# A change to a kernel

A Trainium2 kernel in raw Bass. Each change is traced through the code before it is run; then its result is given, and at the end why.

## The inputs

From the reference program:

~~~python
D_MODEL = 1024
BATCH = 1
SEQ = 256
DEPTH = 2
GRID_W = 64
CTX_LEN = 256
N_MIXERS = 3
D_FF = 4 * D_MODEL
DEEPNORM_ALPHA = (2 * DEPTH) ** 0.25
DEEPNORM_BETA = (8 * DEPTH) ** -0.25
LN_EPS = 1e-5
RMS_EPS = 1e-6
GLA_HEADS = 4
GLA_DK = D_MODEL // 2
GLA_DV = D_MODEL
GLA_HK = GLA_DK // GLA_HEADS
GLA_HV = GLA_DV // GLA_HEADS
GLA_RANK = 16
GLA_GATE_NORM = 16.0
GLA_CHUNK = 64
GLA_IN = 2 * GLA_DK + 2 * GLA_DV + 2 * GLA_RANK
SSD_DI = 2 * D_MODEL
SSD_HEADDIM = 64
SSD_HEADS = SSD_DI // SSD_HEADDIM
SSD_GROUPS = 8
SSD_REP = SSD_HEADS // SSD_GROUPS
SSD_STATE = 128
SSD_CONV = 5
SSD_CHUNK = 64
SSD_GN = SSD_GROUPS * SSD_STATE
SSD_CONV_DIM = SSD_DI + 2 * SSD_GN
SSD_IN = SSD_DI + SSD_CONV_DIM + 2 * SSD_HEADS
HY_ORDER = 2
HY_SHORT = 3
HY_EMB = 33
HY_FW = 64
HY_DECAY_TARGET = 1e-2
HY_FAST_DECAY = 0.3
HY_SLOW_DECAY = 1.5
HY_FILTER_GAIN = 0.05
HEAD_DIM = 64
N_SLOTS = D_MODEL // HEAD_DIM
CONV_CH = D_MODEL // 2
CONV_W = 3
NA_HEADS = N_SLOTS // 2
NA_ROWS = 8
def setup_inputs(seed=0):
    out = dict(first_inputs(seed))
    for name, value in second_inputs(seed + 1).items():
        if name != "x":
            out[name + "_2"] = value
    return out
def setup_inputs(seed=0):
    import zlib
    import numpy as np
    out = dict(_drawn_inputs(seed))
    spreads = {}
    factors = {'gla_b_a2': 3.145,
     'gla_norm': 6.79,
     'ssd_conv_b': 6.527,
     'ssd_d': 5.824,
     'ssd_norm': 6.71,
     'ev_q_g_2': 8.0,
     'ev_k_g_2': 8.0,
     'ev_rpb_2': 8.0,
     'od_cq_g_2': 8.0,
     'od_ck_g_2': 8.0,
     'od_sink_2': 8.0,
     'od_dq_g_2': 8.0,
     'od_dk_g_2': 8.0,
     'od_lam_q2_2': 8.0,
     'od_lam_k2_2': 8.0,
     'od_subln_g_2': 4.792}
    for name, (base, spread) in spreads.items():
        noise = np.random.default_rng([zlib.crc32(name.encode()), seed]).standard_normal(out[name].shape)
        drawn = base * np.exp(spread * noise) if base else spread * noise
        out[name] = jnp.asarray(drawn.astype(out[name].dtype))
    for name, factor in factors.items():
        out[name] = (out[name] * factor).astype(out[name].dtype)
    return out
~~~

## The kernel

This version passes the check below. Parts that the changes do not touch are left out, as marked.

~~~python
from contextlib import ExitStack
import itertools
import math
import numpy as np
import concourse.bass as bass
from concourse import mybir
F32 = mybir.dt.float32
ALU = mybir.AluOpType
ACT = mybir.ActivationFunctionType
AX = mybir.AxisListType
P = 128
EXP_LN = "natural_log_exp_and_others"
D = 1024
KD = D // P
LAT = 256
CTX = 256
TOK = LAT + CTX
# ... lines 18 to 68 left out
    def given(self):
        self.made += 1
        return self.sem, 1
# ... lines 72 to 83 left out
    def wait(self, n=None):
        self.eng.wait_ge(self.sem, self.n if n is None else n)
class Banks:
    def __init__(self, banks, full, free):
        self.banks, self.full_sem, self.free_sem, self.base = banks, full, free, 0
# ... lines 89 to 91 left out
    def empty(self, pe, i):
        g = self.base + i
        if g >= self.count:
            pe.wait_ge(self.free_sem[g % self.count], g // self.count)
        return self.banks[g % self.count]
    def full(self, eng, i):
        eng.wait_ge(self.full_sem, self.base + i + 1)
        return self.banks[(self.base + i) % self.count]
    def freed(self, eng, i):
        g = self.base + i
        eng.wait_ge(self.free_sem[g % self.count], g // self.count + 1)
    def release(self, eng, i):
        eng.drain().then_inc(*self.free(i))
    def free(self, i):
        return self.free_sem[(self.base + i) % self.count], 1
class Weights:
    def __init__(self, slots, landed):
        self.slots, self.landed, self.plan, self.done = slots, landed, [], []
        self.dmas = [0] * SLOTS
    def block(self, pe, pieces, kt):
        n = len(self.plan)
        self.plan.append((pieces, kt))
        self.dmas[n % SLOTS] += len(pieces)
        pe.wait_ge(self.landed[n % SLOTS], 16 * self.dmas[n % SLOTS])
        return self.view(n)
    def reserve(self, sem, count):
        n = len(self.plan)
        self.plan.append(([], KD))
        self.done.append((sem, count))
        return self.slots[n % SLOTS]
    def arrived(self, eng, n):
        count = sum(len(self.plan[m][0]) for m in range(n % SLOTS, n + 1, SLOTS))
        eng.wait_ge(self.landed[n % SLOTS], 16 * count)
        return self.view(n)
# ... lines 126 to 129 left out
    def used(self, sem, count):
        self.done.append((sem, count))
class Ring:
    def __init__(self, landed):
        self.landed, self.dmas = landed, [0] * len(landed)
        self.plan, self.done, self.vacant, self.second_pass = [], [], {}, None
    def lay(self, parts):
        self.parts, self.at = parts, (0, 0)
# ... lines 138 to 141 left out
        self.at = part, off + size
        return self.parts[part][0], self.parts[part][1][:, off:off + size], off, off + size
    def block(self, pe, pieces, kt):
        n = len(self.plan)
        at = self.place(kt * sum(p.shape[-1] for p in pieces))
        self.plan.append((pieces, kt, at))
        self.dmas[n % len(self.landed)] += len(pieces)
        pe.wait_ge(self.landed[n % len(self.landed)], 16 * self.dmas[n % len(self.landed)])
        return self.view(n)
    def view(self, n):
        return self.plan[n][2][1].rearrange("p (k c) -> p k c", k=self.plan[n][1])
    def used(self, sem, count):
        self.done.append((sem, count))
    def overlapped(self, n):
        name, _, a, b = self.plan[n][2]
        return [m for m in range(n) if self.plan[m][2][0] == name and self.plan[m][2][2] < b and a < self.plan[m][2][3]]
    def empty(self, sync, n):
        name = self.plan[n][2][0]
        if not any(self.plan[m][2][0] == name for m in range(n)):
            for sem, count in self.vacant[name]:
                sync.wait_ge(sem, count)
        earlier = self.overlapped(n) + ([n - len(self.landed)] if n >= len(self.landed) else [])
        if earlier:
            sync.wait_ge(*self.done[max(earlier)])
def build(nc, I, out, stop=None):
    ctx = ExitStack()
    with ctx:
        def sb(name, shape):
            return ctx.enter_context(nc.sbuf_tensor(name, shape, F32))
        def sem(name):
            return ctx.enter_context(nc.semaphore(name))
        const = sb("const", [P, C_KEPT])
        hT = sb("hT", [P, KD, TOK])
        uT = sb("uT", [P, KD, TOK])
# ... lines 176 to 192 left out
        full_sem = sem("products")
        free_sem = [sem(f"bank_free{i}") for i in range(NBANK)]
        W = Weights(slots, [sem(f"weights_landed{i}") for i in range(SLOTS)])
        signals = {}
        BLOCKS = 11
        R = Ring([sem(f"rows_landed{i}") for i in range(BLOCKS)])
        def S(name):
            if name not in signals:
                signals[name] = Signal(sem(name))
            return signals[name]
# ... lines 203 to 209 left out
        rows, col = [], {}
# ... lines 211 to 252 left out
        class Stage:
# ... lines 254 to 256 left out
            pooled = False
# ... lines 258 to 260 left out
            def act(self, act, B, ch):
                pass
            def dve(self, dve, B, ch):
                pass
            def pool(self, pool, B, ch):
                pass
# ... lines 267 to 281 left out
        halves = sb("halves", [P, 2, TOK])
# ... lines 283 to 304 left out
        class Start(Stage):
# ... lines 306 to 389 left out
            def block(self, pe, c):
                rows = S("ada_rows")
                w = W.block(pe, [I["ada_w"][:, q * D + 256 * c:q * D + 256 * c + 256] for q in range(2)], KD)
                for k in range(KD):
                    for g in range(4):
                        ins = pe.matmul(ada_rows_bank[32 * g:32 * g + 32, c * P:c * P + P], sT[:, k, :],
                                        w[:, k, g * P:g * P + P], start=(k == 0), stop=(k == KD - 1))
                ins.then_inc(*rows.given())
                W.used(rows.sem, rows.made)
# ... lines 399 to 444 left out
            def dve(self, dve, B, ch):
                dve.memset(sT[:, :, :], 0.0).then_inc(*S("cond_clear").given())
                dve.memset(wa2[0:32, :, :], 0.0).then_inc(*S("wa2_clear").given())
                for eps, c in eps_col.items():
                    dve.memset(c, eps)
                for k in range(KD):
                    bank = B.full(dve, self.X + k)
                    dve.tensor_copy(hT[:, k, :], bank[:, :]).then_inc(*B.free(self.X + k))
                self.copy_vectors(dve, B, self.ROWS, 0)
                B.freed(dve, self.ROWS)
                for c in range(self.BLOCKS):
                    self.modulation(dve, c)
# ... lines 457 to 475 left out
        class AdaGuest:
# ... lines 477 to 508 left out
            def load(self, act, n):
                if self.first + n >= ROOMS:
                    act.wait_ge(guest_summed, self.first + n - ROOMS + 1)
                blk, layer, at, _ = self.items[n]
# ... lines 513 to 521 left out
            def loads(self, act, place):
                if place in self.copy_at:
                    n, _ = self.copy_at[place]
# ... lines 525 to 530 left out
            def sums(self, dve, ch, place):
# ... lines 532 to 550 left out
            def dve(self, dve, ch):
                dve.wait_ge(guest_summed, self.first + self.total)
                for blk, layer, q, ns in self.finish:
                    m, b0 = mods[2 * blk + layer], col[f"ada_b{blk}"] + 48 * layer + 8 * q
                    part = m[:, 8 * q:8 * q + 8, 0:ns]
                    dve_link(ch, dve.tensor_tensor(part, part, bc(VT[:, b0:b0 + 8], ns), ALU.add))
                    ada_finish(dve, ch, blk, layer, (q,), ns)
                dve.drain().then_inc(*S("guest_read").given())
# ... lines 559 to 753 left out
        def feature_major(pe, B, i, w, c0, x, kt, t0, t1, m=P, ready=None):
            bank = B.empty(pe, i)
            for k in range(kt):
                if ready:
                    ready(pe, k)
                ins = pe.matmul(bank[0:m, 0:t1 - t0], w[:, k, c0:c0 + m], x[:, k, t0:t1], start=(k == 0),
                                stop=(k == kt - 1))
                if k == kt - 1:
                    ins.then_inc(full_sem, 1)
# ... lines 763 to 774 left out
        def token_major(pe, B, i, w, c0, c1, x, kt, t):
            bank = B.empty(pe, i)
            for k in range(kt):
                ins = pe.matmul(bank[:, 0:c1 - c0], x[:, k, t * P:t * P + P], w[:, k, c0:c1], start=(k == 0),
                                stop=(k == kt - 1))
            ins.then_inc(full_sem, 1)
# ... lines 781 to 801 left out
            def act(self, act, B, ch):
                if self.norm:
                    self.norm.act_begin(act)
                for k in range(KD):
                    if self.norm:
                        self.norm.act_tile(act, B, k)
                if self.norm:
                    self.norm.act_end(act, B, ch)
# ... lines 810 to 842 left out
        class Tiles:
            def __init__(self, v):
                u, n = v.shape[1] // 2, v.shape[2] // 2
                self.u, self.n = u, n
                self.c11, self.c12 = v[:, 0:u, 0:n], v[:, 0:u, n:2 * n]
                self.c21, self.c22 = v[:, u:2 * u, 0:n], v[:, u:2 * u, n:2 * n]
                self.second = v[:, u:2 * u, :].rearrange("p u (s t) -> p u s t", s=2)
            def part(self, bank):
                return bank[:, 0:self.u * self.n].rearrange("p (u t) -> p u t", u=self.u)
            def both(self, bank):
                return self.part(bank).unsqueeze(2).broadcast_to([P, self.u, 2, self.n])
        class RowTiles(Tiles):
            def __init__(self, v):
                u, n = v.shape[1] // 2, v.shape[2] // 2
                self.u, self.n = u, n
                self.c11, self.c12 = v[:, 0:u, 0:n], v[:, u:2 * u, 0:n]
                self.c21, self.c22 = v[:, 0:u, n:2 * n], v[:, u:2 * u, n:2 * n]
                self.second = v[:, :, n:2 * n].rearrange("p (s u) t -> p u s t", s=2)
        class Seven:
            ORDER = ("11", "12", "S1", "22", "S2", "S4", "S3")
# ... lines 863 to 876 left out
            def order(units):
                first = [(q, name) for q in (0, 1) for name in ("11", "12")]
                return first + [(q, name) for q in range(units) for name in Seven.ORDER if (q, name) not in first]
            def token_sum(self, dve, step):
                made = S("token_sums")
                if step > 1:
                    dve.wait_ge(made.sem, made.made)
                out, a, b = {1: (self.t1, self.x12, self.x11), 2: (self.t2, self.x22, self.t1),
                             4: (self.t4, self.t2, self.x21), 3: (self.t3, self.t2, self.x11)}[step]
                dve.tensor_tensor(out, a, b, ALU.subtract).then_inc(*made.given())
            @staticmethod
            def blocks(w):
                h, c = w.shape[1] // 2, w.shape[2] // 2
                return w[:, 0:h, 0:c], w[:, h:2 * h, 0:c], w[:, 0:h, c:2 * c], w[:, h:2 * h, c:2 * c]
            def product(self, pe, bank, w, name, fresh, streamed=None, rows=False):
# ... lines 892 to 926 left out
            def act(act, B, c, i):
                bank = B.full(act, i)
                act.activation(c.c21, c.part(bank), ACT.Copy).then_inc(*B.free(i))
# ... lines 930 to 954 left out
        class Hidden(Stage):
            joined = True
            pooled = True
# ... lines 958 to 966 left out
            def at(self, q):
                return lambda name: self.index[q, name]
            def made(self, tiles):
                return S("hid_done").sem, self.quads_before + -(-tiles // 4)
            def pe_units(self, pe, B, columns):
                views = {}
                for i, (q, name) in enumerate(self.order):
# ... lines 974 to 980 left out
                    if name == "S3":
                        W.used(full_sem, B.base + i + 1)
# ... lines 983 to 985 left out
            def pool(self, pool, B, ch):
                for q, n in enumerate(self.blocks):
                    Seven.pool(pool, B, W.arrived(pool, n), self.at(q))
# ... lines 989 to 994 left out
        class HiddenRelu2(Hidden):
# ... lines 996 to 1000 left out
            def tiles(self, q):
# ... lines 1002 to 1011 left out
            def act(self, act, B, ch):
                if self.guest:
                    self.guest.begin(act)
                if self.ctx:
                    act.dma_start(self.ctx_row, I["ctx_2"].rearrange("o (t p) d -> p (o t) d", p=P))\
                       .then_inc(S("bias_loads").sem, 16)
                for i, (q, name) in enumerate(self.order):
                    if name == "11":
                        Seven.act(act, B, Tiles(self.tiles(q)), i)
                    if self.guest:
                        self.guest.loads(act, i)
                    if name == "S3":
                        B.freed(act, i)
                        h = self.tiles(q)
                        ch.wait(ch(act.activation(h, h, ACT.Relu)))
                        act.activation(h, h, ACT.Square).then_inc(*S("hid_done").given())
            def dve(self, dve, B, ch):
                self.token_sums(dve, B)
                for i, (q, name) in enumerate(self.order):
                    Seven.dve(dve, B, Tiles(self.tiles(q)), self.at(q), name)
                    if self.guest:
                        self.guest.sums(dve, ch, i)
                if self.ctx:
                    for k in range(KD):
                        bank = B.full(dve, 56 + k)
                        dve.tensor_copy(hT[:, k, LAT:TOK], bank[:, 0:CTX]).then_inc(*B.free(56 + k))
                    S("ctx_in").given()
                    dve.drain().then_inc(S("ctx_in").sem, 1)
        class HiddenSwiglu(Hidden):
# ... lines 1041 to 1048 left out
            def tiles(self, q):
# ... lines 1050 to 1056 left out
            def act(self, act, B, ch):
                if self.guest:
                    self.guest.begin(act)
                for i, (q, name) in enumerate(self.order):
                    if name == "11":
                        if q % 2 and q > 1:
                            act.wait_ge(S("hid_done").sem, self.quads_before + q // 2)
                        Seven.act(act, B, Tiles(self.tiles(q)), i)
                    if self.guest:
                        self.guest.loads(act, i)
                    if name == "S3" and q % 2 == 0:
                        B.freed(act, i)
                        h = self.tiles(q)
                        act.activation(h, h, ACT.Silu).then_inc(*S("silu").given())
                act.preload_act_table_set(EXP_LN)
            def dve(self, dve, B, ch):
                self.token_sums(dve, B)
                for i, (q, name) in enumerate(self.order):
                    Seven.dve(dve, B, Tiles(self.tiles(q)), self.at(q), name)
                    if self.guest:
                        self.guest.sums(dve, ch, i)
                    if name == "S3" and q % 2:
                        dve.wait_ge(*S("silu").taken("dve"))
                        B.freed(dve, i)
                        h = self.tiles(q - 1)
                        dve.tensor_tensor(h, h, self.tiles(q), ALU.mult).then_inc(*S("hid_done").given())
        down_stages = []
        class Down(Stage):
            joined = True
            pooled = True
# ... lines 1087 to 1105 left out
            def at(self, c, u):
                return lambda name: self.index[c, u, name]
            def pe(self, pe, B):
                for i, (c, u, name) in enumerate(self.order):
# ... lines 1110 to 1116 left out
                    if name == "S3":
                        W.used(full_sem, B.base + i + 1)
                self.norm.pe(pe, B)
            def pool(self, pool, B, ch):
                for j, n in enumerate(self.blocks):
                    Seven.pool(pool, B, W.arrived(pool, n), self.at(j // self.NU, j % self.NU))
# ... lines 1123 to 1196 left out
        def heads(v, off, n=P):
# ... lines 1198 to 1207 left out
        class GlaProject(Stage):
            UNITS = {"k": 512, "v0": 1024, "v1": 1536, "g0": 2048, "g1": 2560}
# ... lines 1210 to 1219 left out
            pooled = True
# ... lines 1221 to 1225 left out
            def at(self, u):
                return lambda name: self.index[u, name]
            def pe(self, pe, B):
                w_in = I["gla_w_in"][0]
                for i, (kind, j) in enumerate(self.order):
# ... lines 1231 to 1246 left out
                    if kind == "a":
                        w = W.block(pe, [w_in[:, 3072:3104]], KD)
                        feature_major(pe, B, i, w, 0, uT, KD, 0, TOK, m=32)
                        W.used(full_sem, B.base + i + 1)
                        self.seven = Seven(uT[:, :, :], 0, store=W.reserve(full_sem, B.base + i + 1))
                        continue
                    if j == "11":
                        if kind == "g0":
# ... lines 1255 to 1257 left out
                            W.reserve(full_sem, B.base + self.index["g1", "S3"] + 1)
# ... lines 1259 to 1262 left out
                    if j == "S3":
                        W.used(full_sem, B.base + i + 1)
            def pool(self, pool, B, ch):
                for u, n in zip(self.UNITS, self.blocks):
                    Seven.pool(pool, B, W.arrived(pool, n), self.at(u))
            def act(self, act, B, ch):
                self.guest.begin(act)
                for i, (kind, j) in enumerate(self.order):
                    if kind == "q":
                        act.activation(g_q[:, j, :], B.full(act, i)[:, :], ACT.Copy, scale=float(P) ** -0.5).then_inc(*B.free(i))
                    elif kind == "rows" and j == 1:
                        act.wait_ge(S("loads").sem, 16 * len(stages[0].later_loads()))
                        act.drain().then_inc(*S("ready").given())
# ... lines 1276 to 1303 left out
            def dve(self, dve, B, ch):
                dve.memset(g_a[32:33, :], 1.0)
                for i, (kind, j) in enumerate(self.order):
                    if kind == "rows":
                        Start.copy_vectors(dve, B, i, j)
                        if j == NT - 1:
# ... lines 1310 to 1313 left out
                            dve_link(ch, dve.drain())
                    elif kind == "a":
                        dve.tensor_copy(g_a[0:32, :], B.full(dve, i)[0:32, :]).then_inc(*B.free(i))
                        S("a_rows").given()
                        dve.drain().then_inc(S("a_rows").sem, 1)
                        for step in (1, 2, 4, 3):
                            self.seven.token_sum(dve, step)
                    elif kind == "logit":
# ... lines 1322 to 1325 left out
                        dve.drain().then_inc(*B.free(i))
# ... lines 1327 to 1336 left out
        class GlaScan(Stage):
# ... lines 1338 to 1374 left out
            def decays(act, ch, s):
# ... lines 1376 to 1388 left out
                act.drain().then_inc(*S("cum_free").given())
                S("gla_el").given()
                act.drain().then_inc(S("gla_el").sem, 1)
# ... lines 1392 to 1446 left out
            def act(self, act, B, ch):
                self.decays(act, ch, 1)
                for s, (z, t, n) in enumerate(self.steps):
                    if n < 3:
                        i = self.index["turn", s, 0]
                        bank = B.full(act, i)
                        act.activation(l_kt, bank[:, :].rearrange("p (h t) -> p h t", h=HQ), ACT.Copy).then_inc(*B.free(i))
                    if s - 1 in self.gates:
                        self.square(act, B, s - 1)
                    for b in range(0 if self.second[s] else 2):
                        i = self.index["out", s, b]
                        bank = B.full(act, i)
                        act.activation(g_o[:, 4 * b:4 * b + 4, t * P:t * P + P], bank[:, :].rearrange("p (h t) -> p h t", h=4),
                                       ACT.Copy).then_inc(*B.free(i))
# ... lines 1461 to 1480 left out
            def square(self, act, B, s):
# ... lines 1482 to 1516 left out
            def dve(self, dve, B, ch):
                self.ends(dve, ch, 1)
                for s, (z, t, n) in enumerate(self.steps):
# ... lines 1520 to 1537 left out
                    for b in range(2 if self.second[s] else 0):
                        i = self.index["out", s, b]
                        first = [u for _, u, _ in self.steps].index(t)
# ... lines 1541 to 1556 left out
                    if n < 3:
                        S("gla_s").given()
                        dve.drain().then_inc(S("gla_s").sem, 1)
# ... lines 1560 to 1588 left out
        class Begun:
# ... lines 1590 to 1605 left out
            def finish(self, pe, B):
                self.add(pe, range(self.n), self.k, self.kt)
                W.used(full_sem, B.base + self.n)
        class Ssd(Stage):
# ... lines 1610 to 1612 left out
            def __init__(self, begun):
# ... lines 1614 to 1670 left out
                for ev in order:
                    kind, k, _ = ev
# ... lines 1673 to 1687 left out
            def pe(self, pe, B):
                w_in = I["ssd_w_in"][0]
                w = None
                for ev in self.order:
                    kind, k, j = ev
                    i = self.index.get(ev)
                    if kind == "project":
# ... lines 1695 to 1702 left out
                        if j == 3:
                            W.used(full_sem, B.base + i + 1)
                    if kind == "dt":
# ... lines 1706 to 1712 left out
                        W.used(full_sem, B.base + i + 1)
                    if kind == "z":
                        w_z = W.block(pe, [w_in[:, k * P:k * P + P]], KD)
                        feature_major(pe, B, i, w_z, 0, uT, KD, 0, LAT)
                        W.used(full_sem, B.base + i + 1)
# ... lines 1718 to 1749 left out
                    if kind == "products":
# ... lines 1751 to 1754 left out
                        if t < 2:
                            bank = B.empty(pe, i)
                            for pair in range(2):
                                heads = [(h, bank[64 * (h % 2):64 * (h % 2) + 64, pair * P:pair * P + P])
# ... lines 1759 to 1769 left out
                    if kind == "begin":
                        tiles, k0, k1 = (((0,), 0, 12), ((1,), 0, 12), ((0, 1), 12, 14))[k]
# ... lines 1772 to 1778 left out
            def act(self, act, B, ch):
                ch.wait(ch(act.activation(alog[:, :], alog[:, :], ACT.Exp)))
                for ev in self.order:
                    kind, k, j = ev
                    i = self.index.get(ev)
                    if kind == "project":
# ... lines 1785 to 1787 left out
                        act.activation(s_raw[:, j, 0:n, 2:2 + LAT], bank[:, 0:n * LAT].rearrange("p (s t) -> p s t", s=n),
                                       ACT.Copy).then_inc(*B.free(i))
# ... lines 1790 to 1805 left out
                    if kind == "turn":
                        bank = B.full(act, i)
                        act.activation(s_xb[:, k % 2, j * 384:j * 384 + 384], bank[:, 0:384], ACT.Copy).then_inc(*B.free(i))
                    if kind == "rows":
                        bank = B.full(act, i)
                        ch.wait(ch(act.activation(s_rows, bank[:, 0:P], ACT.Copy)))
                        act.dma_start(cum_rows, s_rows).then_inc(S("rows_kept").sem, 16)
                        act.drain().then_inc(*B.free(i))
# ... lines 1814 to 1840 left out
                        act.wait_ge(S("squares").sem, S("squares").made)
# ... lines 1842 to 1847 left out
            def dve(self, dve, B, ch):
                dve.memset(arena[:, 9088:9088 + 4 * 2 * PADW], 0.0).then_inc(*S("padded").given())
                for ev in self.order:
# ... lines 1851 to 1873 left out
                    if kind == "convolve":
# ... lines 1875 to 1887 left out
                        if k < NG - 1:
                            dve.drain().then_inc(*S("conv").given())
# ... lines 1890 to 1958 left out
        m_k = arena_at(8192, 6, TOK)
        m_v = arena_at(11264, 4, 640)
# ... lines 1961 to 1966 left out
        def head_square(act, x, n, T):
            act.wait_ge(*S("head").taken("act"))
# ... lines 1969 to 1978 left out
        class EvenProject(Stage):
            joined = True
            pooled = True
            FLIPS = [(raw, first, heads, c) for raw, first, heads in m_braw for c in range(0, heads * 384, 512)]
            UNITS = {"q": 1536, "k": 2048, "b": 0, "c": 512, "u": 1024, "v": 2560}
# ... lines 1984 to 2000 left out
            def at(self, u):
                return lambda name: self.index[u, name]
            def head(self, n):
                return (m_q if n < 4 else m_k)[:, n % 4, :], "ev_q_g_2" if n < 4 else "ev_k_g_2"
            def pe(self, pe, B):
                S("rstd_used").passed("pe", 8)
                w_in, views = I["ev_w_in_2"][0], {}
                self.seven = Seven(uT[:, :, :], 0, store=W.reserve(full_sem, B.base))
                for i, (kind, j) in enumerate(self.order):
                    if kind == "sum":
                        head_sum(pe, B, i, j, TOK)
                    elif kind == "flip":
                        raw, _, heads, c = self.FLIPS[j]
# ... lines 2014 to 2019 left out
                    else:
                        if j == "11":
                            if kind == "c":
                                W.reserve(full_sem, B.base + self.index["v", "S3"] + 1)
# ... lines 2024 to 2030 left out
                        if j == "S3":
                            W.used(full_sem, B.base + i + 1)
# ... lines 2033 to 2035 left out
            def pool(self, pool, B, ch):
                for u, n in zip(self.UNITS, self.blocks):
                    Seven.pool(pool, B, W.arrived(pool, n), self.at(u))
# ... lines 2039 to 2068 left out
            def dve(self, dve, B, ch):
# ... lines 2070 to 2074 left out
                for i, (kind, j) in enumerate(self.order):
# ... lines 2076 to 2078 left out
                    elif kind == "flip":
                        raw, first, heads, c = self.FLIPS[j]
# ... lines 2081 to 2088 left out
                    else:
                        Seven.dve(dve, B, self.out[kind], self.at(kind), j)
                        if kind in "qk" and j == "S3":
                            B.freed(dve, i)
                            for _ in range(4):
                                dve.drain().then_inc(*S("head").given())
# ... lines 2095 to 2102 left out
        class Attention(Stage):
# ... lines 2104 to 2136 left out
            def turn(self, pe, B, u, a):
# ... lines 2138 to 2156 left out
            def turn_outputs(self, pe, B, u):
                dst, src, gain, made = self.turns[u]
                for m in made:
                    B.freed(pe, self.order["o", m, 0])
# ... lines 2161 to 2164 left out
            def pe(self, pe, B):
                for j in self.steps():
                    if j + 2 < len(self.units):
                        self.scores(pe, B, j + 2)
                    if self.has(j):
                        for a in range(self.turned(j)):
                            self.turn(pe, B, j, a)
                    if self.has(j - 1):
                        self.outputs(pe, B, j - 1)
                    if j - 3 in self.turns:
                        self.turn_outputs(pe, B, j - 3)
            def copy_turned(self, act, B, u):
# ... lines 2177 to 2179 left out
                for a in range(self.turned(u)):
                    i = self.order["t", u, a]
                    act.activation(uT[:, 4 + 2 * (u % 2) + a, 0:nk], B.full(act, i)[:, 0:nk], ACT.Copy).then_inc(*B.free(i))
            def exponentials(self, act, B, u):
# ... lines 2184 to 2191 left out
                act.drain().then_inc(*S("pr").given())
            def output_root(self, act, B, ch, u):
# ... lines 2194 to 2196 left out
                ch.wait(ch(act.drain()))
                ch.wait(ch(act.activation(x[:, 1:2], rc[:, 1:2], ACT.Ln, scale=1.0 / P, bias=x[:, 0:1])))
                act.activation(x[:, 1:2], x[:, 1:2], ACT.Exp, scale=-0.5).then_inc(*S("root").given())
            def act(self, act, B, ch):
                for j in self.steps():
                    if self.has(j):
                        self.copy_turned(act, B, j)
                    if self.has(j - 2) and self.units[j - 2]["sub"]:
                        self.output_root(act, B, ch, j - 2)
                    if self.has(j + 2):
                        self.exponentials(act, B, j + 2)
# ... lines 2208 to 2234 left out
            def combine(self, dve, ch, u):
                den, _, rc, x = self.stats(u)[2:6]
# ... lines 2237 to 2243 left out
            def dve(self, dve, B, ch):
                for j in self.steps():
# ... lines 2246 to 2260 left out
                    if j - 3 in self.turns:
                        dst, src, gain, made = self.turns[j - 3]
                        i = self.order["f", j - 3, 0]
                        dve.tensor_scalar(dst, B.full(dve, i)[:, 0:P * len(src)], gain, None, ALU.mult).then_inc(*B.free(i))
        def even_attention():
            units = []
            for f, t in itertools.product(range(4), range(4)):
# ... lines 2268 to 2270 left out
                units.append(dict(
                    maps=[(m_q[r:r + 64, f, t * P:t * P + P], m_k[r:r + 64, f, ks:TOK]) for r in (0, 64)], nk=TOK - ks, sink=None,
                    bias=[m_bias[:, h, 2 - 2 * t:6 - 2 * t, :].rearrange("p m c -> p (m c)") for h in hs] if lat else None,
                    v=[[m_v[:, j, h * 64:h * 64 + 64] for j in range(ks // P, 4)] for h in hs], sub=False,
                    o=m_y[:, 4 + f, t * P:t * P + P]))
            return units, {}
        def odd_attention():
            rows = m_o.rearrange("p (t c) -> p t c", t=2)
            units, turns, diff = [], {}, {}
            for f, t in itertools.product(range(4), range(2)):
                hs = (2 * f, 2 * f + 1)
                units.append(dict(
                    maps=[(m_ql[r:r + 64, f, t * P:t * P + P], m_k[r:r + 64, h // 4, :]) for r, h in zip((0, 64), hs)],
                    nk=TOK, sink=2 * f, bias=2 * [late_const(C_SWA + t * LAT, LAT)], sub=False,
                    v=[[m_v[:, j, 64 * (h // 4):64 * (h // 4) + 64] for j in range(4)] for h in hs],
                    o=m_y[:, f, t * P:t * P + P]))
            for d, t in itertools.product(range(4), range(2)):
                diff[d, t] = len(units)
                units.append(dict(
                    maps=[(m_ql[64 * i:64 * i + 64, 4 + d, t * P:t * P + P], m_k[64 * i:64 * i + 64, 2 + d, :])
                          for i in range(2)], nk=TOK, sink=None, bias=None, sub=True,
                    v=[[m_v[:, j, P + d * P:P + d * P + P] for j in range(4)]], o=rows[:, t, 512 + d * P:512 + d * P + P]))
                if t:
                    turns[len(units) - 1] = (m_y[:, 4 + d, 0:LAT], [rows[:, t, 512 + d * P:512 + d * P + P] for t in range(2)],
                                             sub_gain, [diff[d, t] for t in range(2)])
# ... lines 2296 to 2338 stand in the diff
                        c = first[kind]
                        w = W.block(pe, [I["od_w_in_2"][0][:, c:c + (256 if kind == "ck" else 512)]], KD)
                    if kind == "cq":
                        if j == 0:
                            first_features(pe, B, [(n, w, n * P, P) for n in range(4)], LAT)
                    elif kind == "dq":
                        feature_major(pe, B, i, w, j * P, uT, KD, 0, LAT)
                    elif kind == "ck":
                        pe.wait_ge(*S("u_ctx").taken("pe", KD))
# ... lines 2348 to 2357 stand in the diff
                        pe.wait_ge(*S("rstd_used").taken("pe"))
                        bank = B.empty(pe, i)
                        pe.matmul(bank[:, 0:LAT], rot, self.head(j)[0][:, 0:LAT], start=True, stop=True).then_inc(full_sem, 1)
                    elif kind == "twin":
                        if j == 0:
                            pe.wait_ge(*S("rope_in").taken("pe"))
                        bank = B.empty(pe, i)
                        pe.matmul(bank[:, :], late_const(C_DUP + j * P, P), m_k[:, 0, :], start=True,
                                  stop=True).then_inc(full_sem, 1)
                    elif kind == "lam":
# ... lines 2368 to 2374 stand in the diff
                act.dma_start(sinks[:, 0:8], flat(I["od_sink_2"]).partition_broadcast(P)).then_inc(S("bias_loads").sem, 16)
                N = len(self.heads)
                for kind, j in self.order:
                    i = self.index.get((kind, j))
                    if kind == "sum":
                        rstd_act(act, B, ch, j, i, self.head(j)[2], 64, RMS_EPS)
                    if kind == "square":
                        x, _, T = self.head(j)
# ... lines 2383 to 2390 stand in the diff
            def dve(self, dve, B, ch):
                cos, sin = late_const(C_COS, LAT), late_const(C_SIN, LAT)
                dve.wait_ge(S("late_const").sem, 16)
                dve.tensor_tensor(small[0:64, 56:57], lamv[0:64, 0:1], lamv[0:64, 1:2], ALU.mult)
                dve.tensor_tensor(small[0:64, 57:58], lamv[0:64, 2:3], lamv[0:64, 3:4], ALU.mult).then_inc(*S("lam").given())
# ... lines 2396 to 2401 stand in the diff
                        B.release(dve, i)
                    if kind == "sum":
                        x, gain, T = self.head(j)
                        head_scale(dve, B, i, j, x, gain, T)
                    if kind == "turn":
                        x, _, T = self.head(j)
                        x = x[:, 0:LAT]
                        bank = B.full(dve, i)
                        dve.tensor_tensor(m_turned, bank[:, 0:LAT], sin, ALU.mult)
                        dve_link(ch, dve.tensor_tensor(x, x, cos, ALU.mult))
                        B.release(dve, i)
                        ins = dve.tensor_tensor(x, x, m_turned, ALU.add)
                        if self.heads[j][0] == "ck":
                            ins.then_inc(*S("rope_in").given())
                        else:
                            dve_link(ch, ins)
                    if kind == "twin":
                        B.full(dve, self.index["twin", 1])
                        dve.tensor_copy(m_k[:, j, :], B.full(dve, i)[:, :]).then_inc(*B.free(i))
                    if kind == "lam":
                        B.freed(dve, i)
                        dve_link(ch, dve.tensor_tensor(lam_t, small[:, 59:60], small[:, 58:59], ALU.subtract))
                        dve_link(ch, dve.tensor_scalar(lam_t, lam_t, -LAM_INIT, None, ALU.add))
# ... lines 2425 to 2436 left out
        class Router(Stage):
# ... lines 2438 to 2440 left out
            def pe(self, pe, B):
                w = W.block(pe, [I["moe_router_2"][0]], KD)
                bank = B.empty(pe, self.LOGITS)
                for k in range(KD):
                    pe.wait_ge(*S("u_lat").taken("pe"))
                    ins = pe.matmul(bank[0:NE, 0:LAT], w[:, k, :], uT[:, k, 0:LAT], start=(k == 0), stop=(k == KD - 1))
                ins.then_inc(full_sem, 1)
                W.used(full_sem, B.base + self.LOGITS + 1)
                for i in range(4):
                    t, c = i // 2, i % 2
                    bank = B.empty(pe, self.TURN[i])
                    for j in range(4):
                        ins = pe.transpose(bank[:, j * P:j * P + P], uT[:, 4 * c + j, t * P:t * P + P], ident)
                    ins.then_inc(full_sem, 1)
                    if i == 0:
                        B.freed(pe, self.LOGITS)
# ... lines 2457 to 2461 left out
                R.vacant["uT"] = [(full_sem, B.base + self.TURN[3] + 1)]
# ... lines 2463 to 2471 left out
                for i in range(4):
                    B.freed(pe, self.TURN[i])
            def turned(self, act, B, i):
                t, c = i // 2, i % 2
                bank = B.full(act, self.TURN[i])
                act.activation(m_xt[:, t, c * 512:c * 512 + 512], bank[:, :], ACT.Copy).then_inc(*B.free(self.TURN[i]))
            def act(self, act, B, ch):
                self.turned(act, B, 0)
                self.turned(act, B, 1)
                act.wait_ge(*S("dti").taken("act"))
                for t in range(2):
                    ins = act.activation(lg[:, 2, t, :], lg[:, 0, t, :], ACT.Exp, bias=small[:, 56 + t:57 + t])
                ins.then_inc(*S("dtx").given())
                self.turned(act, B, 2)
                self.turned(act, B, 3)
            def dve(self, dve, B, ch):
# ... lines 2488 to 2508 left out
                dve.drain().then_inc(S("picked").sem, 1)
# ... lines 2510 to 2561 left out
        class Experts(Stage):
# ... lines 2563 to 2605 left out
            def hidden_pe(self, pe, B, e):
                used = S("expert_rows")
                for k in range(KD):
# ... lines 2609 to 2622 left out
                    if k < KD - 1:
                        ins.then_inc(*used.given())
                        R.used(used.sem, used.made)
                    else:
                        R.used(B.full_sem, B.base + i + 1)
            def output_pe(self, pe, B, e):
                used = S("expert_rows")
                pe.wait_ge(*S("hid_turned").taken("pe", self.groups[e]))
                banks = [B.empty(pe, self.index["output", e, s]) for s in range(self.groups[e])]
                for a, b in QCUTS:
# ... lines 2633 to 2640 left out
                    if b < QT:
                        ins.then_inc(*used.given())
                        R.used(used.sem, used.made)
                    else:
                        R.used(B.full_sem, B.base + self.index["output", e, self.groups[e] - 1] + 1)
# ... lines 2646 to 2656 left out
            def pe(self, pe, B):
# ... lines 2658 to 2663 left out
                if self.n == 0:
                    R.vacant["arena"] = [(B.full_sem, B.base + self.index["slots", 0, 3] + 1)]
# ... lines 2666 to 2674 left out
            def gather_act(self, act, B, half_):
                at, n = self.half(half_)
                for k in range(0, KD, 2):
                    i = self.index["gather", half_, k]
                    bank = B.full(act, i)
                    act.activation(self.x[:, k, at], bank[:, 0:n], ACT.Copy).then_inc(*B.free(i))
# ... lines 2681 to 2701 left out
            def pick(self, dve, half_):
# ... lines 2703 to 2707 left out
                dve.drain().then_inc(S("gate_cols").sem, 1)
# ... lines 2709 to 2714 left out
            def dve(self, dve, B, ch):
# ... lines 2716 to 2726 left out
                dve.drain().then_inc(S("gate_cols").sem, 1)
# ... lines 2728 to 2737 left out
                for e in range(NE + 1):
# ... lines 2739 to 2748 left out
                    if e:
                        dve_link(ch, dve.drain())
# ... lines 2751 to 2769 left out
            def dve(self, dve, B, ch):
                for i in range(4):
                    bank = B.full(dve, i)
                    dve.tensor_copy(self.orow[:, i // 2, 512 * (i % 2):512 * (i % 2) + 512], bank[:, :]).then_inc(*B.free(i))
            def act(self, act, B, ch):
                for t in range(2):
                    for c in range(2):
                        B.freed(act, 2 * t + c)
                    act.dma_start(out[0, t * P:t * P + P, :], self.orow[:, t, :]).then_inc(S("stored").sem, 16)
                act.wait_ge(S("stored").sem, 32)
# ... lines 2780 to 2824 left out
        block = ctx.enter_context(nc.Block())
# ... lines 2826 to 2832 left out
        def run(name, eng, ch):
            B, own = Banks(banks_t, full_sem, free_sem), Banks(banks_t, expert_full, expert_free)
            barriers = [0]
            def stage(n, st):
                if n and not st.joined:
                    eng.drain().then_inc(stage_done[name], 1)
# ... lines 2839 to 2852 left out
            eng.drain().then_inc(experts_done[name], 1)
# ... lines 2854 to 2858 left out
        def _(pe):
            run("pe", pe, None)
        @block.scalar
        def _(act):
            run("act", act, Chain(act, chain_sem["act"]))
        @block.vector
        def _(dve):
            run("dve", dve, Chain(dve, chain_sem["dve"]))
        @block.gpsimd
        def _(pool):
# ... lines 2869 to 2878 left out
        def _(sync):
# ... lines 2880 to 2894 left out
            def stream_experts(blocks):
                sync.wait_ge(S("ranked").sem, 1)
                chosen = {}
                for n in blocks:
                    pieces, kt, _ = R.plan[n]
# ... lines 2900 to 2939 left out
~~~

## The check

Each version is built for the chip and then run in the instruction-level simulator with its race detector on. The run must end, and the outputs must be finite and agree with the reference within bounds. A version can fail by a data race, a semaphore race, a deadlock, NaN or inf, wrong values, a read of memory that it has not written, or a refusal by the build. The simulator fills memory that was never written with NaN and refuses most reads of bytes that still belong to an earlier tile. The race detector takes semaphore waits and drains, with what follows from them, as order. Queue order serves between TensorE's matmuls and transposes, except in the row-tile case below; on another engine it does not order a compute instruction's write after an earlier compute instruction's read, whatever the distance. It also counts as data races, when nothing orders them, two engines on one PSUM bank and 32-partition quadrant, reads included; two matmuls from different row tiles of one tiling mode into one bank and quadrant; and two Pool instructions in which different Q7 cores both read or both write the same 16 partitions, the cores being counted from each operand's start partition. A wait on an engine's compute instruction covers its earlier compute instructions. Most reads of SBUF or PSUM bytes last written under another tensor's name are refused, padding included.

## Change 1, to the kernel above

~~~diff
--- before.py
+++ after.py
@@ -2296,43 +2296,61 @@
             return units, turns
         class OddProject(Stage):
             joined = True
+            pooled = True
+            UNITS = {"dk": 1280, "dv": 1792}
             def __init__(self):
                 tiles = [("cq", j) for j in range(4)] + [("dq", j) for j in range(4)] + [("ck", 0)]
-                tiles += [("cv", j) for j in range(4)] + [("dk", j) for j in range(4)] + [("dv", j) for j in range(4)]
-                heads = [tile for tile in tiles if tile[0] in ("cq", "dq", "ck", "dk")]
-                self.heads, order, sums, turns = heads, [], 0, 0
+                tiles += [("cv", j) for j in range(4)]
+                heads = [tile for tile in tiles if tile[0] in ("cq", "dq", "ck")]
+                order, sums, turns = [], 0, 0
                 for i, tile in enumerate(tiles):
                     order.append(tile)
-                    if i >= 4 and sums < len(heads) and tiles.index(heads[sums]) < i:
+                    if i >= 4:
                         order.append(("sum", sums))
                         sums += 1
-                    if turns < sums - 2 or (turns < sums and tile[0] == "dv" and tile[1]):
+                    if turns < sums - 2:
                         order.append(("turn", turns))
                         turns += 1
-                    if order[-1] == ("turn", 9):
-                        order += [("twin", 0), ("twin", 1)]
-                    if tile == ("cv", 3):
-                        order.append(("lam", 0))
-                while turns < len(heads):
-                    if sums <= turns:
-                        order.append(("sum", sums))
-                        sums += 1
-                    order.append(("turn", turns))
-                    turns += 1
+                order.append(("lam", 0))
+                beside = {("dk", "12"): [("turn", 7)], ("dk", "S1"): [("turn", 8)], ("dk", "S2"): [("twin", 0), ("twin", 1)]}
+                for n, name in enumerate(Seven.ORDER[0:6]):
+                    beside["dv", name] = ([("sum", 9 + n)] if n < 4 else []) + ([("turn", 7 + n)] if n >= 2 else [])
+                for u in self.UNITS:
+                    for name in Seven.ORDER:
+                        order += [(u, name)] + beside.get((u, name), [])
+                self.heads = heads + [("dk", j) for j in range(4)]
                 self.index = {ev: i for i, ev in enumerate(order)}
                 self.products = len(order)
-                for n in range(len(heads)):
-                    after = [heads[n]] + ([("sum", n - 2)] if n >= 2 else [])
+                for n, head in enumerate(self.heads):
+                    after = [head if head in heads else ("dk", "S3")] + ([("sum", n - 2)] if n >= 2 else [])
                     order.insert(max(order.index(ev) for ev in after) + 1, ("square", n))
-                self.order = order
+                self.order, self.blocks = order, []
+                self.out = {"dk": Tiles(m_k[:, 2:6, :]), "dv": RowTiles(m_v[:, :, P:P + 512])}
+            def at(self, u):
+                return lambda name: self.index[u, name]
+            def pool(self, pool, B, ch):
+                for u, n in zip(self.UNITS, self.blocks):
+                    Seven.pool(pool, B, W.arrived(pool, n), self.at(u))
             def head(self, n):
                 kind, j = self.heads[n]
                 x = {"cq": m_ql[:, j, :], "dq": m_ql[:, 4 + j, :], "ck": m_k[:, 0, :], "dk": m_k[:, 2 + j, :]}[kind]
                 return x, f"od_{kind}_g_2", x.shape[1]
             def pe(self, pe, B):
-                first = dict(cq=0, dq=512, ck=1024, dk=1280, dv=1792)
+                first = dict(cq=0, dq=512, ck=1024)
                 for kind, j in self.order:
                     i = self.index.get((kind, j))
+                    if j == "11":
+                        if kind == "dk":
+                            store = W.reserve(full_sem, B.base + self.index["dv", "S3"] + 1)
+                            self.seven = Seven(uT[:, :, :], 0, store=store)
+                        c = self.UNITS[kind]
+                        self.blocks.append(len(W.plan))
+                        w = W.block(pe, [I["od_w_in_2"][0][:, c:c + 512]], KD)
+                    if kind in self.UNITS:
+                        self.seven.product(pe, B.empty(pe, i), w, j, kind == "dk", rows=kind == "dv")
+                        if j == "S3":
+                            W.used(full_sem, B.base + i + 1)
+                        continue
                     if (kind, j) == ("turn", 0):
                         pe.wait_ge(S("late_const").sem, 16)
                     if kind in first and j == 0:
@@ -2348,10 +2366,6 @@
                         feature_major(pe, B, i, w, 0, uT, KD, 0, TOK)
                     elif kind == "cv":
                         token_major(pe, B, i, w, P, 2 * P, uT, KD, j)
-                    elif kind == "dk":
-                        feature_major(pe, B, i, w, j * P, uT, KD, 0, TOK)
-                    elif kind == "dv":
-                        token_major(pe, B, i, w, 0, 512, uT, KD, j)
                     elif kind == "sum":
                         head_sum(pe, B, i, j, self.head(j)[2])
                     elif kind == "turn":
@@ -2368,7 +2382,7 @@
                         pe.wait_ge(*S("lam").taken("pe"))
                         bank = B.empty(pe, i)
                         pe.matmul(bank[:, 0:2], one[0:64, :], small[0:64, 56:58], start=True, stop=True).then_inc(full_sem, 1)
-                    if (kind, j) in (("cq", 3), ("dq", 3), ("cv", 3), ("dk", 3), ("dv", 3)):
+                    if (kind, j) in (("cq", 3), ("dq", 3), ("cv", 3)):
                         W.used(full_sem, B.base + i + 1)
             def act(self, act, B, ch):
                 act.dma_start(late, I["const"][:, C_KEPT:C_END]).then_inc(S("late_const").sem, 16)
@@ -2383,8 +2397,8 @@
                         head_square(act, x, j, T)
                     if kind == "cv":
                         act.activation(m_v[:, j, 0:P], B.full(act, i)[:, 0:P], ACT.Copy).then_inc(*B.free(i))
-                    if kind == "dv":
-                        act.activation(m_v[:, j, P:P + 512], B.full(act, i)[:, :], ACT.Copy).then_inc(*B.free(i))
+                    if j == "11":
+                        Seven.act(act, B, self.out[kind], i)
                     if kind == "lam":
                         act.activation(small[:, 58:60], B.full(act, i)[:, 0:2], ACT.Exp).then_inc(*B.free(i))
                 rstd_drop(act, N)
@@ -2396,6 +2410,16 @@
                 dve.tensor_scalar(sub_gain, vc("subln"), 1.0 - LAM_INIT, None, ALU.mult)
                 for kind, j in self.order:
                     i = self.index.get((kind, j))
+                    if kind in self.UNITS:
+                        Seven.dve(dve, B, self.out[kind], self.at(kind), j)
+                        if (kind, j) == ("dk", "S3"):
+                            B.freed(dve, i)
+                            for _ in range(4):
+                                dve.drain().then_inc(*S("head").given())
+                    if (kind, j) == ("cv", 3):
+                        B.full(dve, i)
+                        for step in (1, 2, 4, 3):
+                            self.seven.token_sum(dve, step)
                     if (kind, j) in self.heads:
                         x, _, T = self.head(self.heads.index((kind, j)))
                         dve.tensor_copy(x, B.full(dve, i)[:, 0:T]).then_inc(*S("head").given())
~~~

### Trace

1. The diff, in order.
 - `pooled = True`, `UNITS`: OddProject gains a Pool part for dk and dv.
 - `__init__`: the tile list stops at cv. Sums 9..12, turns 7..12 and the twins go into `beside`. Squares are inserted with a new `after`.
 - `self.out`: dk as `Tiles` on `m_k[:, 2:6, :]`, dv as `RowTiles` on `m_v[:, :, P:P + 512]`.
 - `pe`: one `W.reserve`, two weight blocks and 14 products. The old dk/dv matmuls and their `W.used` go.
 - `act`: the dv copy becomes `Seven.act` at "11".
 - `dve`: `Seven.dve`, four "head" drains after dk S3, and four token sums at cv 3.

2. Base order. The 13 tiles run i = 0..12. Sum i-4 follows each tile from i = 4, so sums 0..8 are placed. A turn needs `turns < sums - 2`: turn 0 comes at i = 6 and turn 6 at i = 12. Then lam. In dk, turn 7 follows "12", turn 8 follows S1, and the twins follow S2. Turn 8 is head 8 = ck, so `rope_in` precedes twin 0. In dv: sum 9 after "11", sum 10 after "12", sum 11 and turn 9 after S1, sum 12 and turn 10 after "22", turn 11 after S2, turn 12 after S4. All 13 sums and turns appear once, and each turn follows its sum.

3. Weight bookkeeping. Do plan and done stay aligned? cq, dq and ck/cv each append a plan entry and then a done entry at j = 3. `reserve` appends both at once; dk appends at "11" and S3; dv likewise. They stay aligned. The store's done count is `dv S3 + 1`, so a later block in that slot waits for the last product that can read the token sums.

4. Store slot. May DVE write it at cv 3? `B.full(dve, i)` waits for cv 3's product. The Trainium skill's TensorE page says matmuls complete in program order, so every earlier PE read of that slot is done. The ctx half of uT is also complete then: ck waits `S("u_ctx").taken("pe", KD)` before reading it. `token_sum` waits on its own earlier count for steps 2, 4 and 3. Each sum is [P, 4, 256]; step 1 writes into uT in place, and the other three make 3072 fp32 values, which fit in a slot the size of a [P, 8, 512] weight block.

5. Shapes. `m_k[:, 2:6, :]` is [P, 4, 512], giving u = 2, n = 256 and a 512-column bank part, one PSUM bank. `m_v[:, :, 128:640]` is [P, 4, 512] within a 640-wide tile. The row variant swaps c12 and c21, which suits token-major output. Pool sees weight slots in SBUF only, so no PSUM operand is added there.

6. Head counts. DVE gives "head" once for each of cq, dq and ck: 9. `("dk", "11")` is not in `self.heads`, whose dk entries carry integers, so no stray copy occurs. After dk S3, `B.freed` and four drains bring 13. ACT takes one per square. The first square after dk S3 waits for 10, the first drain, and all four dk tiles are final by then. Closed for the head data.

7. Square positions. The insertion is `order.insert(max(order.index(ev) for ev in after) + 1, ("square", n))`.
 - n = 0: after cq 0. n = 8: after ck 0 and sum 6, and sum 6 is later. Both follow their predecessors.
 - n = 9: `after` is dk S3 and sum 7. dk S3 is later, so square 9 lands directly after dk S3.
 - n = 10: `after` is dk S3 and sum 8. Sum 8 stands at the cv 3 tile, before dk, so the maximum is again dk S3. Square 10 is inserted at that same position and pushes square 9 behind it.
 - n = 11: sum 9 is after dv "11", so square 11 follows it. n = 12: after sum 10.
 The resulting order is dk S3, square 10, square 9, dv "11", sum 9, square 11, dv "12", sum 10, square 12. The old code keyed each head to its own tile and kept squares ascending.

8. Does the reversal matter? `halves` is [P, 2, TOK], and an insertion rule of "after sum n-2" fits two square buffers picked by n % 2. Under that reading, square 10 writes half 0 and square 9 half 1. Both are vacant, because sums 8 and 7 have been read in `rstd_act` on ACT. For PE, sum 9 reads half 1. Its wait stands in lines left out, as does the signal of `head_square`. The printed part, `act.wait_ge(*S("head").taken("act"))`, and the other signals here (`S("rope_in").taken("pe")`, `S("rstd_used").taken("pe")`) count in sequence without n. With a counted square signal, sum 9 waits for the 10th increment, which square 10 now supplies. Square 9 supplies the 11th. The matmul of sum 9 then reads half 1 while ACT's square 9 may still be writing it.

9. Does anything else order square 9 before sum 9 on PE? Between them PE does the dv "11" product: a weight wait, a bank wait and perhaps a Pool wait. The bank wait in `empty` concerns a use one bank cycle earlier, and every ACT release of such a bank precedes square 9 in ACT's order. Turns take `rstd_used`, and none stands between. The printed lines give no edge. Sum 10 would wait for the 11th increment and is safe; sums 11 and 12 match again.

10. Deadlock? Squares 10 and 9 need only the four drains after dk S3. PE's dk products need neither square. The sums in dv come after both squares in ACT's order, and turn 9 follows sum 11 on all engines. No cycle shows.

11. dv consumers. m_v's 512 columns are now written by ACT (c21) and DVE. The boundary to Attention lies in left-out lines; Attention must already order ACT's cv copies and DVE's turned m_k. Nothing in the change removes a printed wait there.

12. Weighing. Store, bookkeeping, counts and shapes close. The one open fault is the swapped squares 10 and 9 against sum 9: with a sequential square count it is an unordered ACT write and PE read of one half of the square buffer, on every schedule. It would be harmless if the hidden signal were kept per half. The forecast is a data race, with the unseen signal as the doubt.

Verdict before the run: it fails with a data race (chance of passing: 39 in 100).

### Result

The version failed with a data race.

~~~text
RaceCondition: Single-core race (core 0)
READ(halves) without proper synchronization with prior op WRITE(halves) which is Activation instruction #1079, but this READ is only synchronized with Activation instructions through #1078.
Prior Instruction I-16452 : ACT Activation wait:S[head]>=19 out=[dt.float32@halves_set+512:[[1024, 128], [1, 512]]] in=[dt.float32@arena_set+9216:[[23936, 128], [1, 512]], 0, 1, 0] func=ActivationFunctionType.Square  update:S[squares]++1
Current Instruction I-7135 :  PE Matmult wait:S[bank_free0]>=131 out=[dt.float32@bank0_set:[[512, 128], [1, 512]]] in=[dt.float32@halves_set+512:[[1024, 128], [1, 512]], dt.float32@const_set+512:[[976, 128], [1, 128]]] start_tensor_calc=True stop_tensor_calc=True tile_size=(128, 128) tile_position=(0, 0)  update:S[products]++1
~~~

## Trying a fix

Steps 7 to 9 found it. Activation #1079 (`S[head]>=19`) reads arena offset 9216, dk 0, and writes `halves_set+512`: square 9, second. PE's sum 9 is ordered only through #1078, square 10. The insertion rule must also place each square after its predecessor.

~~~diff
--- before.py
+++ after.py
@@ -2324,4 +2324,5 @@
                 for n, head in enumerate(self.heads):
                     after = [head if head in heads else ("dk", "S3")] + ([("sum", n - 2)] if n >= 2 else [])
+                    after += [("square", n - 1)] if n else []
                     order.insert(max(order.index(ev) for ev in after) + 1, ("square", n))
                 self.order, self.blocks = order, []
~~~

Square 10 now lands after square 9, so the increment that sum 9 counts comes from square 9. Squares 0 to 8, 11 and 12 keep their places, every square still precedes its sum, and no count or bank index changes. No wait is added, so a deadlock is unlikely. The remaining risk is a second fault in the new products, the token-sum store or the hand-over to Attention, which the first race may have hidden. Chance of passing: 80 in 100.

The patched version passed the check.

The run confirms that the race on `halves` is gone and that no second fault shows; the patched version was not run on a chip. The patch cures the fault: it keeps every part of the change and only swaps two ACT events. "Must" in the try is too strong: a separate signal for each half, which step 12 names, would also tie sum 9 to square 9.

## Why change 1 failed

A semaphore that is counted in sequence stands for the right event only while the signalling engine runs its events in the order in which the waiting engine counts them. The rule comes from the message and the code's count. The Trainium skill's overview says that engines run in parallel and synchronize only through semaphores, so a chip can read a half still being written and get a wrong head statistic.

Before the change, each head had its own tile, and both the tiles and the sums stood in rising order. The later of a square's two anchors therefore rose with n, and the squares stayed ascending. After the change, dk S3 is the later anchor for squares 9 and 10 alike, so the second insertion went in front of the first.

The trace in hindsight. The forecast was right, by the real cause. Steps 7 to 9 decided it, and they hold. Step 8 guessed two things from left-out lines: that the buffer half goes by n % 2 and that the square signal is counted in sequence. The message bears out both for this pair, which closes step 12's doubt about a signal kept per half. The pass of the patched version also shows that the store, bookkeeping, counts and consumers of steps 3 to 6 and 11 raise no fault under the checker.

To carry over. Where events are inserted after a maximum and a change gives several of them one common anchor, write out the resulting order by hand: equal anchors reverse the events, and a semaphore counted in sequence can then stand for the wrong one.
